# A change to a kernel

A Trainium2 kernel in raw Bass. Each change is traced through the code before it is run; then its result is given, and at the end why.

## The inputs

From the reference program:

~~~python
D_MODEL = 1024
BATCH = 1
SEQ = 256
DEPTH = 1
D_MIX = D_MODEL
D_ATT = D_MIX // 2
ATT_HEAD_DIM = 64
ATT_HEADS = D_ATT // ATT_HEAD_DIM
D_MLSTM = D_MIX - D_ATT
MLSTM_HEADS = 4
MLSTM_HEAD_DIM = D_MLSTM // MLSTM_HEADS
IN_WIDTH = 3 * D_ATT + 4 * D_MLSTM + 2 * MLSTM_HEADS
MOBA_BLOCK = 256
MOBA_TOPK = 3
MOBA_Q_CHUNK = 32
ROPE_THETA = 10000.0
MLSTM_CHUNK = 128
CONV_WIDTH = 4
N_GROUPS = 4
EXPERTS_PER_GROUP = 8
N_EXPERTS = N_GROUPS * EXPERTS_PER_GROUP
TOP_K_EXPERTS = 2
D_EXPERT = 512
MOE_BLOCK_ROWS = 256
NORM_EPS = 1e-6
NEG_INF = -1e30
DEPTH_2 = 2
N_MEM = 256
EPS = 1e-6
SEQ_WIDTH = 2 * D_MODEL
XA_HEADS = 4
XA_HEAD_DIM = D_MODEL // XA_HEADS
XA_WIDTH = XA_HEADS * XA_HEAD_DIM
MIX_WIDTH = SEQ_WIDTH + XA_WIDTH
GLA_HEADS = 4
GLA_DK = (D_MODEL // 2) // GLA_HEADS
GLA_DV = SEQ_WIDTH // GLA_HEADS
GLA_RANK = 16
GLA_TAU = 16.0
GLA_CHUNK = 64
S5_GROUP = 16
S5_GROUPS = SEQ_WIDTH // S5_GROUP
S5_STATE = 64
S5_CHUNK = 128
S5_DT_MIN = 1e-3
S5_DT_MAX = 1e-1
def setup_inputs(seed=0):
    out = dict(first_inputs(seed))
    for name, value in second_inputs(seed + 1).items():
        if name != "x":
            out[name + "_2"] = value
    return out
def setup_inputs(seed=0):
    import zlib
    import numpy as np
    out = dict(_drawn_inputs(seed))
    spreads = {}
    factors = {'norm1_g': 5.428,
     'conv_b': 8.0,
     'attn_out_g': 7.101,
     'mlstm_out_g': 8.0,
     'norm2_g': 3.912,
     'b_rg': 8.0,
     'b_re': 7.808,
     'norm_w_2': 3.109,
     'mem_norm_w_2': 8.0,
     'gla_gate_bias_2': 2.916,
     'gla_out_norm_w_2': 6.811,
     's5_lam_re_2': 200.0,
     's5_b_glu_2': 64.0,
     'final_norm_w_2': 22.489,
     's5_lam_im_2': 25.304,
     's5_log_step_2': 27.68,
     's5_b_re_2': 35.664,
     's5_b_im_2': 35.544,
     's5_c_re_2': 35.08,
     's5_c_im_2': 35.136}
    for name, (base, spread) in spreads.items():
        noise = np.random.default_rng([zlib.crc32(name.encode()), seed]).standard_normal(out[name].shape)
        drawn = base * np.exp(spread * noise) if base else spread * noise
        out[name] = jnp.asarray(drawn.astype(out[name].dtype))
    for name, factor in factors.items():
        out[name] = (out[name] * factor).astype(out[name].dtype)
    return out
~~~

## The kernel

This version passes the check below. Parts that the changes do not touch are left out, as marked.

~~~python
from contextlib import ExitStack
import numpy as np
import concourse.bass as bass
from concourse import mybir
F32 = mybir.dt.float32
F32R = mybir.dt.float32r
BF16 = mybir.dt.bfloat16
I32 = mybir.dt.int32
U32 = mybir.dt.uint32
ALU = mybir.AluOpType
ACT = mybir.ActivationFunctionType
AX = mybir.AxisListType.X
P = 128
TOK = 256
TT = TOK // P
D = 1024
KD = D // P
# ... lines 18 to 23 left out
TWO_PI = 2.0 * np.pi
# ... lines 25 to 27 left out
ROUND = 12582912.0
# ... lines 29 to 35 left out
T_GLA = T_END_FIRST + 1
# ... lines 37 to 52 left out
N_FIRST_CONST = CONSTS["minus_half"][1]
MIX_CONSTS, N_MIX_CONST = layout(("causal", 512), ("causal_t", 128), ("inv_freq", 32), ("one_hot4", 512))
# ... lines 55 to 68 stand in the diff
class Core:
    def __init__(self, nc, ctx, dram):
        self.nc, self.ctx, self.dram = nc, ctx, dram
# ... lines 72 to 78 left out
        self.sin = self.sb("sin", [P, TT, 32])
        self.cos = self.sb("cos", [P, TT, 32])
        self.mod = self.sb("mod", [P, 32])
        self.ps = ctx.enter_context(nc.psum_tensor("ps", [P, 8, 512], F32))
        self.stage_sems = None
        self.landed = [self.sem(f"weights_landed_{j}") for j in range(RING)]
        self.tile_done = self.sem("tile_done")
# ... lines 86 to 88 left out
    def sem(self, name):
        if self.stage_sems is None:
            return self.ctx.enter_context(self.nc.semaphore(name))
        self.stage_sems.append(self.nc.alloc_semaphore(name))
        return self.stage_sems[-1]
# ... lines 94 to 103 left out
    def col(self, name, i=0, n=1):
        a = COLS[name][0] + i
        return self.cols[:, a:a + n]
    def hold_rows(self, names, ctx):
        self.row_base, end = ROWS[names[0]][0], ROWS[names[-1]][1]
        self.rows = self.sb(f"rows_{names[0]}", [P, end - self.row_base], ctx=ctx)
        return self.rows[:], self.dram["rows"][self.row_base:end].partition_broadcast(P)
    def row(self, name):
        a, b = ROWS[name]
        return self.rows[:, a - self.row_base:b - self.row_base]
# ... lines 114 to 118 left out
def bc(ap, axis, n):
    ap = ap.unsqueeze(axis)
    shape = list(ap.shape)
    shape[axis] = n
    return ap.broadcast_to(shape)
# ... lines 124 to 149 left out
def range_reduce(dve, r, n, ang):
    dve.tensor_scalar(n, ang, 1.0 / TWO_PI, ROUND, ALU.mult, ALU.add)
    dve.drain()
    dve.tensor_scalar(n, n, -ROUND, None, ALU.add)
    dve.drain()
    dve.scalar_tensor_tensor(out=r, in0=n, scalar=-TWO_PI_A, in1=ang, op0=ALU.mult, op1=ALU.add)
    dve.drain()
    dve.scalar_tensor_tensor(out=r, in0=n, scalar=-TWO_PI_B, in1=r, op0=ALU.mult, op1=ALU.add)
    dve.drain()
    dve.scalar_tensor_tensor(out=r, in0=n, scalar=-TWO_PI_C, in1=r, op0=ALU.mult, op1=ALU.add)
    dve.drain()
    return dve.tensor_scalar(r, r, PI, -PI, ALU.min, ALU.max)
def quarter_turn(dve, r, n, angle):
    dve.tensor_scalar(n, angle, PI / 2, -TWO_PI, ALU.is_gt, ALU.mult)
    dve.tensor_scalar(r, angle, float(np.pi / 2), None, ALU.add)
    dve.drain()
    dve.tensor_tensor(r, r, n, ALU.add)
    dve.drain()
    return dve.tensor_scalar(r, r, PI, -PI, ALU.min, ALU.max)
# ... lines 169 to 190 left out
        return self.piece_done, sum(self.tile(q) is None for q, _o in self.pieces[:self.at[p] + 1])
# ... lines 192 to 224 left out
        last = pe.matmul(banks.bank(p)[:, f:f + 1], part[:, f * P:(f + 1) * P], k.c("quarters")[:, 0:1],
                         start=True, stop=True)
# ... lines 227 to 233 left out
def stage_mix(k, a):
    nc, d = k.nc, k.dram
    with ExitStack() as ctx:
# ... lines 237 to 256 left out
        ang, red, redc, turns = (r1[:, 1024 + 64 * i:1088 + 64 * i].rearrange("p (t n) -> p t n", t=TT) for i in range(4))
        t4 = r2[0:4, :].rearrange("p (i t) -> p i t", i=8)
# ... lines 259 to 286 left out
        fm = lambda b0, n: k.ps[:, b0:b0 + n, :].rearrange("p b (f t) -> p (b f) t", f=2)
# ... lines 288 to 291 left out
        quarter = lambda i, h: k.ps[:, i + h // 2, 256 * (h % 2):256 * (h % 2) + 129]
        qT = lambda h, t: qk_mT[:, h, 3 + t * P:3 + (t + 1) * P]
        kT = lambda h, t: qk_mT[:, 4 + h, 3 + t * P:3 + (t + 1) * P]
        with nc.Block() as block:
# ... lines 296 to 502 left out
            def _(act):
# ... lines 504 to 524 left out
                for f in range(6, 8):
                    last = act.activation(k.hT[:, f, :], fm(0, 4)[:, f, :], ACT.Identity, bias=k.mod[:, f:f + 1],
                                          scale=k.mod[:, 8 + f:9 + f])
# ... lines 528 to 549 left out
                def exp(hp):
                    act.wait_ge(masked, hp + 1)
                    for h in range(2):
                        for t in range(TT):
                            i = 2 * h + t
                            last = act.activation(scores[:, hp % 2, h, t, :], scores[:, hp % 2, h, t, :], ACT.Exp,
                                                  bias=mx[:, hp, i:i + 1], accum_out=rs[:, hp, i:i + 1])
# ... lines 557 to 720 left out
                    last = dve.tensor_scalar(k.memT[:, f, :], fm(0, 4)[:, f, :], k.col("mem_norm_w", f), None, ALU.mult)
# ... lines 722 to 886 left out
        last = act.activation(k.hT[:, f, t * P:(t + 1) * P], a["turned_x"](t)[:, f, :], ACT.Identity,
                              bias=k.mod[:, 16 + f:17 + f], scale=k.mod[:, 24 + f:25 + f])
# ... lines 889 to 891 left out
        last = dve.tensor_scalar(k.hT[:, f, t * P:(t + 1) * P], a["turned_x"](t)[:, f, :], k.mod[:, 24 + f:25 + f],
                                 k.mod[:, 16 + f:17 + f], ALU.mult, ALU.add)
# ... lines 894 to 919 left out
        last = dve.tensor_scalar(a["selw"][:, b, t, :], k.c("iota32"), a["rank"][:, t, e], a["comb"][:, t, e],
                                 ALU.is_equal, ALU.mult)
    last.then_inc(a["sel_ready"], 1)
def route_programs(k, a, ctx):
    sb = lambda name, s, dt=F32: k.sb(name, s, dt, ctx=ctx)
    w_router, b_router, by_expert = a["w_router"], a["b_router"], sb("logits_turned", [36, TOK])
# ... lines 926 to 952 left out
    def tensor(pe):
# ... lines 954 to 977 left out
        for t in range(TT):
            for n in range(2):
                rows = slice(64 * n, 64 * n + 64)
# ... lines 981 to 996 left out
    def vector(dve):
        def take_row(m):
            row = k.row("b_g2")[:, 512 * (m - 10):512 * (m - 9)]
# ... lines 1000 to 1298 left out
def stage_first_end(k, a):
    with ExitStack() as ctx:
# ... lines 1301 to 1303 left out
        x_ready, xg_ready, summed, rstd_ready, scaled, turned, half_done, vm_out = (
# ... lines 1305 to 1381 left out
def first_block(k, a):
    with ExitStack() as ctx:
        rows = k.hold_rows(("b_g1", "b_g2"), ctx)
# ... lines 1385 to 1411 left out
        a["parts_in"] = [k.sem(f"mem_part_in_{b}") for b in range(2)]
# ... lines 1413 to 1417 left out
class Strassen:
    PLACE = {"p1": (0, 0), "p6": (0, 1), "p5": (1, 0), "p7": (1, 1), "p4": (2, 0), "p3": (3, 0), "p2": (3, 1)}
    PRODUCTS = ("p1", "p6", "p5", "p7", "p4", "p3", "p2")
    def __init__(self, k, name, first, weight_sums, fresh):
        self.k, self.first, self.weight_sums, self.fresh = k, first, weight_sums, fresh
        self.weights_ready = k.sem(f"{name}_weights_ready")
# ... lines 1424 to 1426 left out
    def sum_weights(self, eng, i):
        n = self.first + i
        b11, b12, b21, b22 = self.weights_of(i)
        t1, t2, t4 = self.weight_sums[i % 2]
        self.k.wait_tile(eng, n)
        if i >= self.fresh:
            eng.wait_ge(self.k.tile_done, n - 1)
        eng.tensor_tensor(t1, b12, b11, ALU.subtract)
        eng.drain()
# ... lines 1436 to 1442 stand in the diff
        s1, s2, s3, s4 = row_sums
        t1, t2, t4 = self.weight_sums[i % 2]
        return {"p1": (a11, b11), "p2": (a12, b21), "p3": (s4, b22), "p4": (a22, t4), "p5": (s1, t1), "p6": (s2, t2),
# ... lines 1446 to 1455 left out
class GateTiles(Strassen):
    def __init__(self, k, rows, row_sums, weight_sums, ctx):
        super().__init__(k, "glu", T_GLU, weight_sums, 2)
        self.rows, self.row_sums = rows, row_sums
        self.rows_ready, self.bank_done, self.bank_read, self.gate_summed = (
            k.sem(f"glu_{n}") for n in ("rows_ready", "bank_done", "bank_read", "summed"))
# ... lines 1462 to 1467 left out
    def dve_rows(self, dve, r):
        dve_row_sums(dve, self.rows_of(r), self.row_sums[r]).then_inc(self.rows_ready, 1)
    def pe_tile(self, pe, i):
# ... lines 1471 to 1473 left out
        pe.wait_ge(self.weights_ready, i + 1)
        factors = self.factors(i, self.rows_of(r), self.row_sums[r])
        for p in self.PRODUCTS:
# ... lines 1477 to 1479 left out
            rows, w = factors[p]
# ... lines 1481 to 1518 left out
class TokenTiles(Strassen):
    def __init__(self, k, name, first, src, row_sums, weight_sums, quarters, spare):
# ... lines 1521 to 1528 stand in the diff
        return self.k.ps[:, 6 + bank, TOK * h:TOK * h + TOK]
    def dve_rows(self, dve):
        dve_row_sums(dve, self.rows_of(), self.row_sums).then_inc(self.rows_ready, 1)
    def pe_products(self, pe, i, bank, products, start):
        factors = self.factors(i, self.rows_of(), self.row_sums)
        for h, p in enumerate(products):
            rows, w = factors[p]
            for kk in range(4):
                last = pe.matmul(self.ps(bank, h), rows[:, kk, :], w[:, kk, :], start=(start and h == 0 and kk == 0),
                                 stop=(kk == 3), skip_group_check=True)
        return last
# ... lines 1540 to 1546 stand in the diff
        if i > 1:
# ... lines 1548 to 1554 left out
    def act_p1(self, act, i):
        act.wait_ge(self.part_done, 3 * i - 2)
        act.activation(self.one, self.ps(0, 0), ACT.Copy).then_inc(self.p1_out, 1)
    def act_c11(self, act, i):
        act.wait_ge(self.part_done, 3 * i)
        act.activation(self.quarters(i)[0], self.ps(0, 0), ACT.Copy).then_inc(self.c11_out, 1)
    def dve_u2(self, dve, i):
        dve.wait_ge(self.p1_out, i)
        dve.tensor_tensor(self.two, self.one, self.ps(0, 1), ALU.add).then_inc(self.u2_out, 1)
        dve.drain()
    def dve_c22(self, dve, i):
        dve.wait_ge(self.part_done, 3 * i - 1)
        dve.tensor_tensor(self.three, self.two, self.ps(1, 0), ALU.add)
        dve.drain()
        dve.tensor_tensor(self.quarters(i)[3], self.three, self.ps(1, 1), ALU.add).then_inc(self.c22_out, 1)
    def dve_rest(self, dve, i):
        _c11, c12, c21, _c22 = self.quarters(i)
        dve.wait_ge(self.k.tile_done, self.first + i + 1)
        dve.tensor_tensor(c21, self.two, self.ps(1, 0), ALU.add)
# ... lines 1574 to 1579 stand in the diff
        factors = self.factors(i, self.rows_of(), self.row_sums)
        for h, p in enumerate(products):
            rows, w = factors[p]
# ... lines 1583 to 1587 left out
class OutProjection(Strassen):
    def __init__(self, k, name, first, zT, bases, row_sums, weight_sums, ctx, fresh=2, sq=None):
        super().__init__(k, f"{name}_out", first, weight_sums, fresh)
        self.zT, self.bases, self.order = zT, bases, OUT_ORDER[name]
        self.row_sums = row_sums
        self.rows_ready = [k.sem(f"{name}_out_rows_ready_{kb}") for kb in range(3)]
        self.bank_done = k.sem(f"{name}_out_bank_done")
        self.added = k.sem(f"{name}_out_added")
        self.summed = k.sem(f"{name}_out_squared")
# ... lines 1597 to 1599 left out
        self.rstd = k.sb(f"{name}_out_rstd", [P, TT], ctx=ctx)
        self.rstd_ready = k.sem(f"{name}_out_rstd_ready")
# ... lines 1602 to 1612 left out
    def dve_rows(self, dve, kb):
        dve_row_sums(dve, self.rows_of(kb), self.sums_of(kb)).then_inc(self.rows_ready[kb], 1)
    def pe_tile(self, pe, i, products=Strassen.PRODUCTS):
# ... lines 1616 to 1621 left out
        for p in products:
            rows, w = factors[p]
# ... lines 1624 to 1669 left out
    def pool_rstd(self, pool):
# ... lines 1671 to 1673 left out
        for j, t in enumerate((1, 0)):
# ... lines 1675 to 1678 left out
            pool.tensor_tensor(out=r, in0=r, in1=self.k.c("minus_half")[:, 0:1], op=ALU.pow).then_inc(self.rstd_ready, 1)
def stage_gla_layer(k, a):
# ... lines 1681 to 1687 stand in the diff
        g, lg = state[:, 0:2, :], state[:, 2:4, :]
        att = eq[:].rearrange("p t n -> p (t n)").rearrange("p (i n) -> p i n", i=8)
        endT = sb("k_end_turned", [P, 4, TT, 64])
        decay, ss, rstd, junk = sb("decay", [P, 16]), sb("o_ss", [P, 8]), sb("o_rstd", [P, 8]), sb("o_sq", [P, 512])
# ... lines 1692 to 1695 left out
        lr, li, ls, th, red, redc, t1, t2, ar, ai = (sb(f"s5_{x}", [P, 64]) for x in (
            "lam_re", "lam_im", "log_step", "th", "red", "redc", "t1", "t2", "ar", "ai"))
        ab, ab_T = sb("s5_ab", [P, 2, 64]), sb("s5_ab_rows_sb", [P, P])
        xn, zT = v[:, :, 0:1024], a["zT"]
# ... lines 1700 to 1703 left out
        c_ready, coef_ready = k.sem("s5_c_ready"), k.sem("s5_coef_ready")
        c_in, c_out = [k.sem(f"s5_c_in_{h}") for h in range(3)], [k.sem(f"s5_c_out_{b}") for b in range(4)]
# ... lines 1706 to 1724 left out
        late = FeatureTiles(k, "gla_fm", T_GLA + 9, k.hT, tiles.row_sums, (large[3:6], large[0:3]),
                            lambda i: [late_dst[i][:, 2 * h:2 * h + 2, t * P:(t + 1) * P] for t in range(TT) for h in range(2)],
                            (halves(junk[:, 0:TOK]), halves(junk[:, TOK:]), halves(out.part[:])))
        late.rows_ready = tiles.rows_ready
# ... lines 1729 to 1739 stand in the diff
                               "s5_ab_copied", "s5_ab_out", "s5_norm_scaled", "s5_norm_turned"))
        keys_done, keys_out = k.sem("s5_keys_half_done"), k.sem("s5_keys_out")
        two = lambda b: k.ps[:, b:b + 2, :]
        fm = lambda x: x.rearrange("p b (f t) -> p (b f) t", f=2)
        lo, hi = k.ps[:, 0:4, :], k.ps[:, 4:8, :]
# ... lines 1745 to 1747 left out
        TM_END, N_LATE = 10, 4
# ... lines 1749 to 1757 left out
        with k.nc.Block() as block:
            @block.sync
            def _(sp):
# ... lines 1761 to 1765 left out
                sp.dma_start(*rows).then_inc(low_in, 16)
# ... lines 1767 to 1781 left out
            def _(pe):
# ... lines 1783 to 1910 left out
                last.then_inc(p_turned, 1)
                out.pe_tile(pe, 1, out.PRODUCTS[1:3])
                pe.wait_ge(pT_ready, 1)
# ... lines 1914 to 1920 left out
                pe.wait_ge(z_ready, 3)
                out.pe_tile(pe, 3)
                out.pe_tile(pe, 4)
                pe.wait_ge(ab_ready, 1)
# ... lines 1925 to 1941 left out
            def _(act):
                def silu(i):
# ... lines 1944 to 1949 stand in the diff
                    act.activation(late_dst[i], late_dst[i], ACT.Silu).then_inc(z_silu, 1)
                tiles.act_p1(act, 1)
                act.wait_ge(abs_ready, 1)
                act.activation(lg, lg, ACT.Exp, scale=-1.0)
                act.drain()
                act.activation(lg, lg, ACT.Ln, bias=1.0).then_inc(log_ready, 1)
# ... lines 1956 to 1961 left out
                act.activation(decay[:], k.ps[:, 0, 0:16], ACT.Exp).then_inc(exp_done, 1)
# ... lines 1963 to 1974 left out
                for i in range(6, TM_END):
                    silu(i)
                    if i < 8:
# ... lines 1978 to 1994 stand in the diff
                    late.act_p1(act, i)
                    late.act_c11(act, i)
                act.wait_ge(max_ready, 1)
# ... lines 1998 to 2000 left out
                last.then_inc(xa_exp_done, 1)
# ... lines 2002 to 2007 left out
                act.activation(ab_T[:], k.ps[:, 0, 0:P], ACT.Copy).then_inc(ab_copied, 1)
# ... lines 2009 to 2011 left out
                for i, (bank, sem, value) in enumerate(((1, keys_done, 1), (4, k.tile_done, T_S5 + 1))):
                    act.wait_ge(sem, value)
                    act.activation(kmT[:, 2 * i:2 * i + 2, :], k.ps[:, bank, :].rearrange("p (f t) -> p f t", f=2),
                                   ACT.Copy).then_inc(keys_out, 1)
            @block.gpsimd
            def _(pool):
                for i in range(1, TM_END):
# ... lines 2019 to 2025 stand in the diff
                    pool.wait_ge(c_in[0 if q < 8 else q // 4 - 1], 16)
# ... lines 2027 to 2040 left out
            def _(dve):
# ... lines 2042 to 2051 left out
                dve.tensor_tensor(g, two(0), bc(k.row("gla_bias"), 1, TT), ALU.add)
# ... lines 2053 to 2076 left out
                dve.tensor_copy(kT[:], fm(two(2))).then_inc(qkT_ready, 1)
# ... lines 2078 to 2100 left out
                tiles.dve_c22(dve, 6)
                dve.wait_ge(o_ready, 1)
                dve.tensor_copy(v[:, 0, :].rearrange("p (h e) -> p h e", h=4), lo).then_inc(tile_out, 1)
# ... lines 2104 to 2144 stand in the diff
                dve.tensor_tensor(t1[:], lr[:], lr[:], ALU.mult)
                dve.tensor_tensor(t2[:], li[:], li[:], ALU.mult)
                dve.drain()
                dve.sem_inc(ab_ready, 1)
                dve.tensor_tensor(a["decay"][:], a["decay"][:], a["decay"][:], ALU.mult)
# ... lines 2150 to 2155 left out
                dve.tensor_tensor(redc[:], ab[:, 1, :], lr[:], ALU.mult)
                dve.tensor_tensor(t2[:], ar[:], li[:], ALU.mult)
                dve.drain()
# ... lines 2159 to 2169 stand in the diff
                dve.tensor_tensor(coef_im[:, :, 0, :], pairs(redc[:]), pairs(t1[:]), ALU.mult)
                dve.drain()
                dve.tensor_tensor(pairs(th[:]), coef_re[:, :, 0, :], pairs(ab[:, 0, :]), ALU.mult)
                dve.tensor_tensor(pairs(t2[:]), coef_im[:, :, 0, :], pairs(ab[:, 1, :]), ALU.mult)
                dve.tensor_tensor(pairs(red[:]), coef_re[:, :, 0, :], pairs(ab[:, 1, :]), ALU.mult)
                dve.tensor_tensor(pairs(redc[:]), coef_im[:, :, 0, :], pairs(ab[:, 0, :]), ALU.mult)
                dve.drain()
                dve.tensor_tensor(coef_re[:, :, 1, :], pairs(th[:]), pairs(t2[:]), ALU.subtract)
# ... lines 2178 to 2201 stand in the diff
                for i in range(8):
                    last = dve.tensor_scalar(p[:, i, :], p[:, i, :], rs[:, i:i + 1], None, ALU.mult)
                last.then_inc(p_ready, 1)
                dve.wait_ge(p_turned, 1)
                dve.tensor_copy(pT, t_ps).then_inc(pT_ready, 1)
# ... lines 2207 to 2210 left out
                dve.tensor_tensor(z, z, fm(hi), ALU.mult).then_inc(z_ready, 1)
# ... lines 2212 to 2218 left out
                for j, t in enumerate((1, 0)):
                    dve.wait_ge(out.rstd_ready, j + 1)
                    dve.tensor_scalar(xn[:, t, :], k.x[:, t, :], out.rstd[:, t:t + 1], None, ALU.mult).then_inc(s5_scaled, 1)
# ... lines 2222 to 2227 left out
def stage_s5_scan(k, a):
    with ExitStack() as ctx:
        sb = lambda name, s: k.sb(name, s, ctx=ctx)
        S = TOK // 2
# ... lines 2232 to 2234 left out
        skip, own = sb("skip", [P, P]), sb("pair_diag", [P, P])
        sin, cos = ([sb(f"s5_{x}{i}", [P, 4, S]) for i in range(2)] for x in ("sin", "cos"))
        z_re, z_im, t_re, t_im = (sb(f"s5_{x}", [P, 4, S]) for x in ("z_re", "z_im", "t_re", "t_im"))
# ... lines 2238 to 2246 stand in the diff
        u_of = lambda q: a["uT"][:, q, :].rearrange("p (c e) -> p e c", e=2)
        vr, vi = (k.ps[:, 0:4, c * S:(c + 1) * S] for c in range(2))
        dsts = [a["uT"][:, 4 * m:4 * m + 4, :] for m in range(4)] + [a["zT"][:, 4 * m:4 * m + 4, :] for m in range(6)]
# ... lines 2250 to 2256 left out
        with k.nc.Block() as block:
            @block.sync
            def _(sp):
# ... lines 2260 to 2275 left out
                sp.dma_start(own[:], k.dram["pair_diag"]).then_inc(own_in, 16)
# ... lines 2277 to 2298 left out
            def _(pe):
                def quarter(j):
                    i, f = j // 2, j % 2
                    m, h = T_S5_SCAN + i // 2, i % 2
                    if f == 0:
                        if h == 0:
                            k.wait_tile(pe, m)
                        if i >= 2:
                            pe.wait_ge(half_out, i - 1)
                    w, out = k.slot(m), half_bank(i)
                    for kk in range(KD):
                        last = pe.matmul(out[:, f, :], w[:, kk, (2 * h + f) * P:(2 * h + f + 1) * P], k.hT[:, kk, :],
                                         start=(kk == 0), stop=(kk == KD - 1))
                    if f:
                        last.then_inc(k.tile_done if h else half_done, 1)
                def bu(q):
# ... lines 2315 to 2317 left out
                    if q:
                        pe.wait_ge(bu_used, q)
                    for c in range(2):
                        for e, w in enumerate((ab, b_fm[:, q % 2])):
                            for j in range(4):
                                rows = slice(32 * j, 32 * j + 32)
                                last = pe.matmul(k.ps[:, j, c * S:(c + 1) * S], w[rows, c, :], u_of(q)[rows, e, :],
                                                 start=(e == 0), stop=(e == 1), skip_group_check=True)
                    last.then_inc(bu_done, 1)
                def skip_product(q):
# ... lines 2328 to 2335 left out
                    last.then_inc(skip_done, 1)
                def y(q):
                    pe.wait_ge(skip_ready, q + 1)
                    pe.wait_ge(rotated, q + 1)
# ... lines 2340 to 2347 left out
                for j in range(4):
                    quarter(j)
# ... lines 2350 to 2359 stand in the diff
                    for j in now[2:]:
                        quarter(j)
# ... lines 2362 to 2376 stand in the diff
                    act.activation(cos[b][:], sin[b][:], ACT.Abs)
                    act.drain()
                    act.activation(sin[b][:], sin[b][:], ACT.Sin, scale=6.2831845)
                    act.activation(cos[b][:], cos[b][:], ACT.Sin, scale=-6.2831845,
                                   bias=a["half_pi"][:]).then_inc(turn_ready, 1)
                def take(i):
# ... lines 2383 to 2396 stand in the diff
                        tables(q + 1)
                    for i in now[1:]:
# ... lines 2399 to 2405 stand in the diff
                    b = b_fm[:, q % 2]
                    for c in range(2):
                        pool.tensor_tensor(t_ab[:, c], b, bc(a_fm[:, q % 2, c, :], 1, 2), ALU.mult)
                    pool.drain()
# ... lines 2410 to 2425 stand in the diff
                        u_of(q), k.ps[:, 4 + q % 2, 0:TOK].rearrange("p (e c) -> p e c", e=2)))
                    dve.scalar_tensor_tensor(out=u, in0=u, in1=out, scalar=k.col("s5_d", q),
# ... lines 2428 to 2434 stand in the diff
                    e_re, e_im = x_re[:, b, :, 1:], x_im[:, b, :, 1:]
                    dve.wait_ge(turn_ready, q + 1)
                    dve.wait_ge(bu_done, q + 1)
                    dve.tensor_tensor(z_re[:], vr, cos[b][:], ALU.mult)
# ... lines 2439 to 2446 stand in the diff
                    dve.drain()
                    for j in range(4):
# ... lines 2449 to 2454 stand in the diff
                    dve.tensor_tensor(t_re[:], z_im[:], sin[b][:], ALU.mult)
                    dve.tensor_tensor(t_im[:], z_re[:], sin[b][:], ALU.mult)
                    dve.drain()
# ... lines 2458 to 2467 stand in the diff
    with ExitStack() as ctx:
        sb = lambda name, s: k.sb(name, s, ctx=ctx)
        sig, p, pT = sb("glu_sig", [P, 2, 4, TOK]), sb("xa1_p", [P, 8, TOK]), sb("xa1_pT", [P, 4, 2, TOK])
        mx, rs = sb("xa1_mx", [P, 8]), sb("xa1_rs", [P, 8])
        rows, rows_in = k.hold_rows(("final_norm",), ctx), k.sem("final_row_in")
        names = ("xa1_scored", "xa1_max_ready", "xa1_exp_done", "xa1_p_ready", "xa1_turned", "xa1_pT_ready", "xa1_out_done",
                 "y_gelu", "z_silu", "sig_ready", "z_ready", "xa1_z_ready", "sig_used", "stored", "normed", "gate_turned", "final_gained", "final_normed_act")
        (scored, max_ready, exp_done, p_ready, turned, pT_ready, out_done, y_gelu, z_silu, sig_ready, z_ready,
         xa_z_ready, sig_used, stored, normed, gate_turned, gained, act_normed) = (k.sem(n) for n in names)
        uT, zT = a["uT"], a["zT"]
# ... lines 2478 to 2491 left out
        with k.nc.Block() as block:
            @block.sync
            def _(sp):
                sp.dma_start(*rows).then_inc(rows_in, 16)
                stream(k, sp, T_GLU, T_END)
                for j, t in enumerate((1, 0)):
                    sp.wait_ge(act_normed, j + 1)
                    if t == 0:
                        sp.wait_ge(normed, 1)
# ... lines 2501 to 2549 left out
            def _(act):
# ... lines 2551 to 2559 left out
                for n in range(4):
# ... lines 2561 to 2563 left out
                    for f in range(4):
                        last = act.activation(sig[:, n % 2, f, :], gate_ps(n)[:, f, :], ACT.Sigmoid,
                                              bias=k.col("s5_b_glu", 4 * n + f))
# ... lines 2567 to 2636 left out
                    dve.tensor_tensor(by_gain[:, t, :], k.x[:, t, :], k.row("final_norm"), ALU.mult).then_inc(gained, 1)
# ... lines 2638 to 2645 left out
        a = {"zT": k.sb("zT", [P, 24, TOK], ctx=ctx), **mem}
# ... lines 2647 to 2712 left out
def kernel(**inputs):
# ... lines 2714 to 2716 left out
    def wide(w, rows=1024, width=512):
# ... lines 2718 to 2743 left out
    def by_feature(v, n):
        return v.reshape(n, P).T
    cols = np.zeros((P, N_COLS), np.float32)
    def put_col(name, value):
        a, b = COLS[name]
        cols[:value.shape[0], a:b] = value
# ... lines 2750 to 2752 left out
    put_col("norm1_g", by_feature(g["norm1_g"][0], 8))
    put_col("norm2_g", by_feature(g["norm2_g"][0], 8))
    put_col("conv_w", g["conv_w"][0].reshape(4, 8, P).transpose(2, 1, 0).reshape(P, 32))
# ... lines 2756 to 2766 stand in the diff
        "x": g["x"].reshape(TT, P, D).transpose(1, 0, 2), "mem": g["mem_2"].reshape(TT, P, D).transpose(1, 0, 2),
# ... lines 2768 to 2783 left out
~~~

## The check

Each version is built for the chip and then run in the instruction-level simulator with its race detector on. The run must end, and the outputs must be finite and agree with the reference within bounds. A version can fail by a data race, a semaphore race, a deadlock, NaN or inf, wrong values, a read of memory that it has not written, or a refusal by the build. The simulator fills memory that was never written with NaN and refuses most reads of bytes that still belong to an earlier tile.

## Change 1, to the kernel above

~~~diff
--- before.py
+++ after.py
@@ -55,14 +55,14 @@
 COLS = {}
 _at = 0
 for _name, _n in (("c", 8), ("b_ada", 32), ("norm1_g", 8), ("norm2_g", 8), ("conv_w", 32), ("conv_b", 8),
-                  ("norm_w_2", 16), ("mem_norm_w", 8), ("s5_d", 16), ("s5_b_glu", 16), ("b_gate", 2)):
+                  ("norm_w_2", 16), ("mem_norm_w", 8), ("gla_out_g", 4), ("s5_d", 16), ("s5_b_glu", 16), ("b_gate", 2)):
     COLS[_name] = (_at, _at + _n)
     _at += _n
 N_COLS = _at
 ROWS = {}
 _at = 0
 for _name, _n in (("b_g1", 1024), ("b_g2", 1024), ("attn_out_g", 512), ("mlstm_out_g", 512), ("norm_f_g", 1024),
-                  ("b_router", 36), ("gla_bias", 512), ("gla_out_g", 512), ("final_norm", 1024)):
+                  ("b_router", 36), ("gla_bias", 512), ("final_norm", 1024)):
     ROWS[_name] = (_at, _at + _n)
     _at += _n
 N_ROWS = _at
@@ -1436,7 +1436,9 @@
         eng.tensor_tensor(t2, b22, t1, ALU.subtract)
         eng.tensor_tensor(b12, b22, b12, ALU.subtract)
         eng.drain()
-        eng.tensor_tensor(t4, b21, t2, ALU.subtract).then_inc(self.weights_ready, 1)
+        eng.tensor_tensor(t4, b21, t2, ALU.subtract).then_inc(self.sums_of_tile(i)[0], 1)
+    def sums_of_tile(self, i):
+        return self.weights_ready, i + 1
     def factors(self, i, rows, row_sums):
         a11, a12, _a21, a22 = rows
         b11, t3, b21, b22 = self.weights_of(i)
@@ -1521,8 +1523,11 @@
         super().__init__(k, name, first, weight_sums, 3)
         self.src, self.row_sums, self.quarters = src, row_sums, quarters
         self.one, self.two, self.three = spare
+        self.late_weights_ready = k.sem(f"{name}_late_weights_ready")
         (self.rows_ready, self.part_done, self.p1_out, self.c11_out, self.u2_out, self.c22_out, self.rest_out) = (
             k.sem(f"{name}_{n}") for n in ("rows_ready", "part_done", "p1_out", "c11_out", "u2_out", "c22_out", "rest_out"))
+    def sums_of_tile(self, i):
+        return self.weights_ready, i
     def rows_of(self):
         return [self.src[:, 4 * j:4 * j + 4, t * P:(t + 1) * P] for t in range(TT) for j in range(2)]
     def ps(self, bank, h):
@@ -1540,7 +1545,7 @@
     def pe_first(self, pe, i):
         self.k.wait_tile(pe, self.first + i)
         pe.wait_ge(self.rows_ready, 1)
-        pe.wait_ge(self.weights_ready, i)
+        pe.wait_ge(*self.sums_of_tile(i))
         if i > 1:
             pe.wait_ge(self.c11_out, i - 1)
         self.pe_products(pe, i, 0, ("p1", "p6"), True).then_inc(self.part_done, 1)
@@ -1574,6 +1579,8 @@
         dve.tensor_tensor(c12, self.two, self.ps(1, 1), ALU.add).then_inc(self.rest_out, 1)
         dve.drain()
 class FeatureTiles(TokenTiles):
+    def sums_of_tile(self, i):
+        return (self.weights_ready, i) if i < 3 else (self.late_weights_ready, i - 2)
     def ps(self, bank, h):
         return super().ps(bank, h).rearrange("p (f t) -> p f t", f=2)
     def pe_products(self, pe, i, bank, products, start):
@@ -1681,7 +1688,7 @@
     with ExitStack() as ctx:
         sb = lambda n, s: k.sb(n, s, ctx=ctx)
         w_rank, w_up, rT = sb("w_rank", [P, KD, 16]), sb("w_up", [16, 512]), sb("rT", [16, TOK])
-        rows = k.hold_rows(("gla_bias", "gla_out_g"), ctx)
+        rows = k.hold_rows(("gla_bias",), ctx)
         xqT, kmT, vm = sb("gla_xqT", [P, 8, TOK]), a["kmT"], a["vm"]
         qk, v, qT, kT = sb("gla_qk", [P, TT, 1024]), sb("gla_v", [P, TT, 2048]), sb("qT", [P, 4, TOK]), sb("kT", [P, 4, TOK])
         state, eq, ek = sb("gate_state", [P, 4, 512]), sb("exp_q", [P, TT, 512]), sb("exp_k", [P, TT, 512])
@@ -1729,11 +1736,11 @@
         names = ("low_rank_in", "gla_half_done", "z_silu_done", "half_out_dve", "r_done", "rT_ready", "g_pre", "g_abs_ready",
                  "g_log_ready", "g_ready", "cum_done", "decay_exp_done", "decayed", "gla_turned", "gla_qkT_ready", "att_done",
                  "att_ready", "state_update_done", "state_ready", "o_tile_out", "o_ready", "o_copied", "o_summed",
-                 "o_rstd_ready", "o_gated", "o_turned", "gla_z_ready", "xa0_scored", "xa0_max_ready", "xa0_exp_done",
+                 "o_rstd_ready", "o_normed", "o_gated", "o_turned", "gla_z_ready", "xa0_scored", "xa0_max_ready", "xa0_exp_done",
                  "xa0_p_ready", "xa0_turned", "xa0_pT_ready", "xa0_out_done")
         (low_in, half_done, z_silu, out_dve, r_done, rT_ready, g_pre, abs_ready, log_ready, g_ready, cum_done, exp_done,
          dec_ready, turned, qkT_ready, att_done, att_ready, upd_done, state_ready, tile_out, o_ready, o_copied, summed,
-         rstd_ready, gated, o_turned, z_ready, scored, max_ready, xa_exp_done, p_ready, p_turned, pT_ready,
+         rstd_ready, normed, gated, o_turned, z_ready, scored, max_ready, xa_exp_done, p_ready, p_turned, pT_ready,
          xa_out) = (k.sem(n) for n in names)
         lam_in, dt_ready, args_ready, trig_ready, ab_ready, ab_turned, ab_copied, ab_out, s5_scaled, s5_turned = (
             k.sem(x) for x in ("lam_in", "dt_ready", "s5_args_ready", "s5_trig_ready", "s5_ab_ready", "s5_ab_turned",
@@ -1944,6 +1951,11 @@
                     act.wait_ge(tiles.rest_out, i)
                     act.drain()
                     act.activation(tm[i], tm[i], ACT.Silu).then_inc(z_silu, 1)
+                def act_normalise(t):
+                    act.wait_ge(rstd_ready, 1)
+                    for h in range(4):
+                        o, i = v[:, t, h * 512:(h + 1) * 512], 4 * t + h
+                        act.activation(o, o, ACT.Copy, scale=rstd[:, i:i + 1]).then_inc(normed, 1)
                 def late_silu(i):
                     act.wait_ge(late.rest_out, i)
                     act.drain()
@@ -1978,17 +1990,20 @@
                         tiles.act_c11(act, i + 2)
                     if i == 6:
                         tiles.act_p1(act, 9)
+                        act_normalise(0)
+                    if i == 7:
+                        act_normalise(1)
                 act.wait_ge(lam_in, 48)
                 act.activation(ls[:], ls[:], ACT.Exp).then_inc(dt_ready, 1)
                 late.act_p1(act, 1)
+                late.act_c11(act, 1)
+                late_silu(1)
+                late.act_p1(act, 2)
+                late.act_c11(act, 2)
                 act.wait_ge(args_ready, 1)
                 act.activation(a["decay"][:], a["decay"][:], ACT.Exp)
                 act.activation(ai[:], red[:], ACT.Sin)
                 act.activation(ar[:], redc[:], ACT.Sin).then_inc(trig_ready, 1)
-                late.act_c11(act, 1)
-                late_silu(1)
-                late.act_p1(act, 2)
-                late.act_c11(act, 2)
                 late_silu(2)
                 act.wait_ge(gated, 2)
                 for i in range(3, N_LATE + 1):
@@ -2019,7 +2034,7 @@
                     tiles.sum_weights(pool, i)
                 pool.wait_ge(summed, 8)
                 rsqrt_mean(k, pool, rstd[:], ss[:], 512).then_inc(rstd_ready, 1)
-                for i in range(1, N_LATE + 1):
+                for i in range(1, 3):
                     late.sum_weights(pool, i)
                 pool.wait_ge(coef_ready, 1)
                 for q in range(16):
@@ -2104,41 +2119,54 @@
                 tiles.dve_rest(dve, 6)
                 dve.wait_ge(o_ready, 2)
                 dve.tensor_copy(v[:, 1, :].rearrange("p (h e) -> p h e", h=4), lo).then_inc(o_copied, 1)
-                def normalise(t):
-                    for h in range(4):
-                        o = v[:, t, h * 512:(h + 1) * 512]
-                        i = 4 * t + h
-                        dve.scalar_tensor_tensor(out=o, in0=o, scalar=rstd[:, i:i + 1], in1=k.row("gla_out_g"),
-                                                 op0=ALU.mult, op1=ALU.mult)
                 for i in (7, 8):
                     tiles.dve_u2(dve, i)
                     tiles.dve_c22(dve, i)
                     tiles.dve_rest(dve, i)
                 tiles.dve_u2(dve, 9)
                 tiles.dve_c22(dve, 9)
-                dve.wait_ge(rstd_ready, 1)
-                normalise(0)
                 tiles.dve_rest(dve, 9)
-                normalise(1)
                 late.dve_u2(dve, 1)
-                dve.wait_ge(dt_ready, 1)
-                dve.tensor_tensor(a["decay"][:], lr[:], ls[:], ALU.mult)
-                dve.tensor_tensor(th[:], li[:], ls[:], ALU.mult)
-                dve.drain()
-                range_reduce(dve, red[:], t1[:], th[:])
-                dve.drain()
-                dve.tensor_scalar(a["turns"][:], red[:], 1.0 / TWO_PI, None, ALU.mult)
-                quarter_turn(dve, redc[:], t1[:], red[:]).then_inc(args_ready, 1)
-                dve.drain()
                 late.dve_c22(dve, 1)
                 for m in range(4):
                     o = v[:, :, m * 512:(m + 1) * 512]
                     dve.wait_ge(z_silu, m + 1)
+                    dve.wait_ge(normed, 8)
                     last = dve.tensor_tensor(o, o, z_tm[m], ALU.mult)
                     if m % 2:
                         last.then_inc(gated, 1)
                 dve.drain()
                 late.dve_rest(dve, 1)
+                def take_turned(r):
+                    dve.wait_ge(o_turned, KD * (r + 1))
+                    for f in range(2):
+                        last = dve.tensor_tensor(zT[:, 8 * r + 4 * f:8 * r + 4 * f + 4, :], fm(lo)[:, 4 * f:4 * f + 4, :],
+                                                 bc(k.col("gla_out_g", 0, 4), 2, TOK), ALU.mult)
+                    last.then_inc(z_ready, 1)
+                    dve.drain()
+                take_turned(0)
+                late.sum_weights(dve, 3)
+                late.dve_u2(dve, 2)
+                late.dve_c22(dve, 2)
+                dve.wait_ge(dt_ready, 1)
+                dve.tensor_tensor(a["decay"][:], lr[:], ls[:], ALU.mult)
+                dve.tensor_tensor(th[:], li[:], ls[:], ALU.mult)
+                dve.drain()
+                range_reduce(dve, red[:], t1[:], th[:])
+                dve.drain()
+                dve.tensor_scalar(a["turns"][:], red[:], 1.0 / TWO_PI, None, ALU.mult)
+                quarter_turn(dve, redc[:], t1[:], red[:]).then_inc(args_ready, 1)
+                dve.drain()
+                take_turned(1)
+                late.dve_rest(dve, 2)
+                late.sum_weights(dve, 4)
+                late.dve_u2(dve, 3)
+                late.dve_c22(dve, 3)
+                out.dve_rows(dve, 0)
+                late.dve_rest(dve, 3)
+                out.sum_weights(dve, 0)
+                late.dve_u2(dve, 4)
+                late.dve_c22(dve, 4)
                 dve.wait_ge(trig_ready, 1)
                 dve.tensor_tensor(ab[:, 0, :], ar[:], a["decay"][:], ALU.mult)
                 dve.tensor_tensor(ab[:, 1, :], ai[:], a["decay"][:], ALU.mult)
@@ -2159,11 +2187,6 @@
                 dve.tensor_tensor(th[:], th[:], red[:], ALU.add)
                 dve.tensor_tensor(redc[:], redc[:], t2[:], ALU.subtract)
                 dve.drain()
-                late.dve_u2(dve, 2)
-                dve.wait_ge(o_turned, KD)
-                dve.tensor_copy(zT[:, 0:8, :], fm(lo)).then_inc(z_ready, 1)
-                dve.drain()
-                late.dve_c22(dve, 2)
                 pairs = lambda x: x.rearrange("p (q j) -> p q j", j=4)
                 coef_re, coef_im = a["coef"][:, 0], a["coef"][:, 1]
                 dve.tensor_tensor(coef_re[:, :, 0, :], pairs(th[:]), pairs(t1[:]), ALU.mult)
@@ -2178,24 +2201,13 @@
                 dve.tensor_tensor(coef_im[:, :, 1, :], pairs(red[:]), pairs(redc[:]), ALU.add)
                 dve.drain()
                 dve.tensor_scalar(a["coef"][:, 2:4], a["coef"][:, 0:2], -1.0, None, ALU.mult).then_inc(coef_ready, 1)
-                dve.wait_ge(o_turned, 2 * KD)
-                dve.tensor_copy(zT[:, 8:16, :], fm(lo)).then_inc(z_ready, 1)
-                dve.drain()
-                late.dve_rest(dve, 2)
-                out.dve_rows(dve, 0)
-                late.dve_u2(dve, 3)
-                out.dve_rows(dve, 1)
-                late.dve_c22(dve, 3)
-                late.dve_rest(dve, 3)
-                out.sum_weights(dve, 0)
-                late.dve_u2(dve, 4)
-                late.dve_c22(dve, 4)
                 late.dve_rest(dve, 4)
                 out.sum_weights(dve, 1)
                 dve.wait_ge(scored, 1)
                 dve.tensor_reduce(mx[:], s_ps[:], AX, ALU.max)
                 dve.drain()
                 dve.tensor_scalar(mx[:], mx[:], -1.0 / 16.0, None, ALU.mult).then_inc(max_ready, 1)
+                out.dve_rows(dve, 1)
                 dve.wait_ge(xa_exp_done, 1)
                 dve.reciprocal(rs[:], rs[:])
                 dve.drain()
@@ -2238,9 +2250,9 @@
         x_re, x_im = (sb(f"s5_{x}", [P, 2, 4, S + 1]) for x in ("x_re", "x_im"))
         b_in, bs_in = ([k.sem(f"s5_{x}_in_{i}") for i in range(2)] for x in ("b", "b_by_state"))
         cb_in, kv_in = [k.sem(f"s5_c_bar_in_{i}") for i in range(3)], k.sem("s5_kv_in")
-        names = ("own_in", "ab_bar_ready", "bu_done", "bu_used", "n_ready", "frac_ready", "turn_ready",
+        names = ("own_in", "ab_bar_ready", "bu_done", "bu_used", "angle_ready", "frac_ready", "turn_ready",
                  "table_used", "rotated", "skip_done", "skip_ready", "y_done", "y_out", "first_half_done", "half_out")
-        (own_in, ab_ready, bu_done, bu_used, n_ready, frac_ready, turn_ready, table_used, rotated, skip_done,
+        (own_in, ab_ready, bu_done, bu_used, angle_ready, frac_ready, turn_ready, table_used, rotated, skip_done,
          skip_ready, y_done, y_out, half_done, half_out) = (k.sem(f"s5_{x}") for x in names)
         N = 16
         even = k.c("iota256").rearrange("p (c e) -> p e c", e=2)[:, 0, :]
@@ -2350,10 +2362,10 @@
                 bu(0)
                 for q in range(N):
                     now = quarters_of[q]
-                    for j in now[:2]:
-                        quarter(j)
+                    quarter(now[0])
                     if q:
                         y(q - 1)
+                    quarter(now[1])
                     if q < N - 1:
                         bu(q + 1)
                     skip_product(q)
@@ -2362,15 +2374,16 @@
                 y(N - 1)
             @block.scalar
             def _(act):
-                def numbers(q):
+                def angles(q):
                     b = q % 2
                     if q >= 2:
                         act.wait_ge(table_used, q - 1)
                     for j in range(4):
-                        act.activation(sin[b][:, j, :], even, ACT.Copy, scale=a["turns"][:, 4 * q + j:4 * q + j + 1],
-                                       bias=ROUND)
+                        turns = a["turns"][:, 4 * q + j:4 * q + j + 1]
+                        act.activation(sin[b][:, j, :], even, ACT.Copy, scale=turns, bias=ROUND)
+                        act.activation(cos[b][:, j, :], even, ACT.Copy, scale=turns)
                     act.drain()
-                    act.activation(sin[b][:], sin[b][:], ACT.Copy, bias=-ROUND).then_inc(n_ready, 1)
+                    act.activation(sin[b][:], sin[b][:], ACT.Copy, bias=-ROUND).then_inc(angle_ready, 1)
                 def tables(q):
                     b = q % 2
                     act.wait_ge(frac_ready, q + 1)
@@ -2383,14 +2396,14 @@
                     act.wait_ge(k.tile_done if i % 2 else half_done, T_S5_SCAN + i // 2 + 1 if i % 2 else i // 2 + 1)
                     d = dsts[i // 2]
                     act.activation(d[:, 2 * (i % 2):2 * (i % 2) + 2, :], half_bank(i), ACT.Copy).then_inc(half_out, 1)
-                numbers(0)
+                angles(0)
                 tables(0)
                 take(0)
                 take(1)
                 for q in range(N):
                     now = halves_of[q]
                     if q < N - 1:
-                        numbers(q + 1)
+                        angles(q + 1)
                     for i in now[:1]:
                         take(i)
                     if q < N - 1:
@@ -2399,7 +2412,14 @@
                         take(i)
             @block.gpsimd
             def _(pool):
+                def fraction(q):
+                    b = q % 2
+                    pool.wait_ge(angle_ready, q + 1)
+                    pool.tensor_tensor(sin[b][:], cos[b][:], sin[b][:], ALU.subtract).then_inc(frac_ready, 1)
+                fraction(0)
                 for q in range(N):
+                    if q >= 2:
+                        fraction(q - 1)
                     if q:
                         pool.wait_ge(bu_done, q)
                     pool.wait_ge(b_in[q % 2], 80 * (q // 2 + 1))
@@ -2410,16 +2430,9 @@
                     pool.tensor_tensor(ab[:, 0, :], t_ab[:, 0, 0, :], t_ab[:, 1, 1, :], ALU.subtract)
                     pool.tensor_tensor(ab[:, 1, :], t_ab[:, 0, 1, :], t_ab[:, 1, 0, :], ALU.add).then_inc(ab_ready, 1)
                     pool.drain()
+                fraction(N - 1)
             @block.vector
             def _(dve):
-                def fraction(q):
-                    b = q % 2
-                    dve.wait_ge(n_ready, q + 1)
-                    for j in range(4):
-                        last = dve.scalar_tensor_tensor(out=sin[b][:, j, :], in0=even,
-                                                        scalar=a["turns"][:, 4 * q + j:4 * q + j + 1], in1=sin[b][:, j, :],
-                                                        op0=ALU.mult, op1=ALU.subtract)
-                    last.then_inc(frac_ready, 1)
                 def take_y(q):
                     dve.wait_ge(y_done, q + 1)
                     u, out = (x.rearrange("p e c -> p c e") for x in (
@@ -2428,7 +2441,6 @@
                                              op0=ALU.mult, op1=ALU.add).then_inc(y_out, 1)
                 dve.memset(x_re[:, :, :, 0:1], 0.0)
                 dve.memset(x_im[:, :, :, 0:1], 0.0)
-                fraction(0)
                 dve.wait_ge(own_in, 16)
                 for q in range(N):
                     b = q % 2
@@ -2439,8 +2451,6 @@
                     dve.tensor_tensor(z_im[:], vi, cos[b][:], ALU.mult)
                     dve.tensor_tensor(t_re[:], vi, sin[b][:], ALU.mult)
                     dve.tensor_tensor(t_im[:], vr, sin[b][:], ALU.mult).then_inc(bu_used, 1)
-                    if q < N - 1:
-                        fraction(q + 1)
                     dve.drain()
                     dve.tensor_tensor(z_re[:], z_re[:], t_re[:], ALU.add)
                     dve.tensor_tensor(z_im[:], z_im[:], t_im[:], ALU.subtract)
@@ -2449,6 +2459,10 @@
                         d = a["decay"][:, 4 * q + j:4 * q + j + 1].broadcast_to([P, S])
                         dve.tensor_tensor_scan(z_re[:, j, :], d, z_re[:, j, :], 0.0, ALU.mult, ALU.add)
                         dve.tensor_tensor_scan(z_im[:, j, :], d, z_im[:, j, :], 0.0, ALU.mult, ALU.add)
+                    dve.wait_ge(skip_done, q + 1)
+                    if q:
+                        take_y(q - 1)
+                    dve.tensor_tensor(skip[:], k.ps[:, 4 + b, 2 * S:3 * S], own[:], ALU.mult).then_inc(skip_ready, 1)
                     dve.drain()
                     dve.tensor_tensor(e_re, z_re[:], cos[b][:], ALU.mult)
                     dve.tensor_tensor(e_im, z_im[:], cos[b][:], ALU.mult)
@@ -2458,10 +2472,6 @@
                     dve.sem_inc(table_used, 1)
                     dve.tensor_tensor(e_re, e_re, t_re[:], ALU.subtract)
                     dve.tensor_tensor(e_im, e_im, t_im[:], ALU.add).then_inc(rotated, 1)
-                    dve.wait_ge(skip_done, q + 1)
-                    if q:
-                        take_y(q - 1)
-                    dve.tensor_tensor(skip[:], k.ps[:, 4 + b, 2 * S:3 * S], own[:], ALU.mult).then_inc(skip_ready, 1)
                     dve.drain()
                 take_y(N - 1)
 def stage_s5_out(k, a, out_dram):
@@ -2756,11 +2766,12 @@
     put_col("conv_b", by_feature(g["conv_b"][0], 8))
     put_col("norm_w_2", by_feature(g["norm_w_2"], 16))
     put_col("mem_norm_w", by_feature(g["mem_norm_w_2"], 8))
+    put_col("gla_out_g", by_feature(g["gla_out_norm_w_2"][0], 4))
     put_col("s5_d", by_feature(g["s5_d_2"][0], 16))
     put_col("s5_b_glu", by_feature(g["s5_b_glu_2"][0], 16))
     put_col("b_gate", g["b_gate"][0].reshape(2, 4).T)
     rows = np.concatenate([b_ada[2], b_ada[5], g["attn_out_g"][0], g["mlstm_out_g"][0], g["norm_f_g"], g["b_rg"][0],
-                           g["b_re"][0], g["gla_gate_bias_2"][0], g["gla_out_norm_w_2"][0], g["final_norm_w_2"]])
+                           g["b_re"][0], g["gla_gate_bias_2"][0], g["final_norm_w_2"]])
     arrays = {
         "weights": weights, "experts": experts, "mem_quarters": mem_quarters, "cols": cols, "rows": rows, **constants(),
         "positions": g["positions"].reshape(TT, P).T,
~~~

### Trace

1. Inventory of the diff.
 - COLS gains `gla_out_g` (4 columns); ROWS loses its 512 entries.
 - `sum_weights` and `pe_first` take their semaphore from `sums_of_tile`; `FeatureTiles` moves tiles 3 and up to `late_weights_ready`.
 - `hold_rows(("gla_bias",))`; new semaphore `normed`.
 - ACT: `act_normalise(0/1)` in place on `v`; late tiles 1 and 2 move ahead of the `args_ready` work.
 - Pool: late weight sums only for tiles 1 and 2.
 - DVE in the GLA stage: `normalise` removed, gating waits on `normed`, `take_turned` scales by the gain, late tiles, S5 arguments, `out.dve_rows` and sums reordered.
 - Scan: `angles` fills sin and cos; `fraction` moves to Pool; the skip block moves before rotation; PE runs `quarter(now[1])` after `y(q-1)`.
 - Host: `put_col` and `rows` concatenation follow.

2. Layout of the gain. `by_feature(g["gla_out_norm_w_2"][0], 4)` turns 512 values into [128, 4], so column c holds features 128c to 128c+127. `rows` drops the same vector between `gla_bias` and `final_norm`, matching ROWS. Does the turned data meet the right column? `take_turned(r)` covers blocks 8r+4f to 8r+4f+3; a head is 512 features, so each f is one head, and `bc(k.col(...,0,4), 2, TOK)` is [P,4,256]. Destination and `fm(lo)[:, 4f:4f+4, :]` have that shape. Gain and gate are both multiplicative, so applying the gain after the gate and transpose gives the same product. Only one input is PSUM, which the Trainium skill's "PSUM — Partial Sum Buffer" requires of VectorE. This closes.

3. Weight-sum semaphores. The base returns `(weights_ready, i+1)`, used for `[0]`, while gate tiles still wait for i+1. TokenTiles: PE waits for i, as before. Late tiles: i=1,2 give values 1,2 from Pool; i=3,4 give `late_weights_ready` 1,2 from DVE. Can one wait be met by two engines? No: each has a single producer. Pool issues `range(1, 3)`, DVE issues 3 and 4, so all four exist.

4. Scratch reuse. Tile 3 writes `weight_sums[1]`, last read by PE for tile 1. `i >= fresh` (3) applies, so DVE waits `tile_done` ≥ T_GLA+9+3-1, which includes late tile 1. `late.dve_rest(dve, 1)` already waited for the same value. Tile 4 waits for late tile 2, after `late.dve_rest(dve, 2)`. No self-block and no overwrite. `out.sum_weights(0)` still follows rest(3), and `out.sum_weights(1)` still follows rest(4).

5. Normalisation on ACT. Who writes `v` and `rstd` first? DVE copies `v[:,0]` and `v[:,1]`, `summed` reaches 8, and Pool then increments `rstd_ready`, for which `act_normalise` waits. The summing lines are partly omitted, but the printed ACT loop over 6..9 contains none. The old DVE waited for `rstd_ready` before `dve_rest(9)`, which ACT's `silu(9)` needs, so any ACT summing must precede that silu, and the loop is fully printed; it lies before the loop. At i=6 ACT issues `act_p1(9)` before waiting, so PE and DVE can proceed with tile 9, while Pool's sum for tile 9 needs its own weight tile landed and, of the earlier tiles, tile 7 only. At i=7, c11(9) precedes `act_normalise(1)`. Increments total 2 × 4 = 8; gating waits for `normed` 8 before its first in-place multiply. Both passes over `v` are ordered.

6. The per-partition scale operand on `ACT.Copy` is the form already used with `scale=a["turns"][...]`; the engine's affine takes [128,1] operands according to the Trainium skill's "ScalarE: Activation LUTs".

7. Late sequence, first trip. ACT: dt_ready, p1(1), c11(1), silu(1). DVE: u2(1), c22(1), gating, rest(1). Gating needs `z_silu` 4, already issued by tiles 6..9. rest(1) releases silu(1), then ACT reaches p1(2). DVE meanwhile waits `o_turned` 8 before u2(2). Could PE need u2(2) before those turns? The PE body is omitted. The old DVE did u2(2) first, so that order alone does not exclude it; old c22(2) came after the turns, so at least the final part of tile 2 is not before them if it reuses bank 1 only after `c22_out`. This remains a small open risk, not a finding.

8. Middle trip. u2(2), c22(2), then DVE waits dt_ready (already given) and produces `args_ready`. ACT asks for it only after c11(2), which depends on tile 2's parts and not on later DVE work. `take_turned(1)` precedes rest(2), as `o_turned` 16 did before. ACT's `silu(2)` follows rest(2), while `trig_ready` is issued before it. DVE consumes `trig_ready` after c22(4); ACT has p1(3) and p1(4) after silu(2) and gated 2, so no circle closes.

9. S5 temporaries. `red` and `redc` are read by ACT before `trig_ready`, and DVE rewrites them only after that wait. The decay product is drained before its Exp. Coefficients complete before `coef_ready`, for which Pool waits after two weight sums. `out.dve_rows(1)` now comes after `scored`; whether PE uses rows 1 before scoring is in omitted lines, so it stays open. `out.dve_rows(0)` reads zT 0:8, written and drained.

10. Scan tables. ACT writes sin with ROUND and cos with the plain product, drains, subtracts ROUND, increments `angle_ready`. Pool waits q+1 and computes cos minus sin, the same fraction as before. ACT overwrites cos only after `frac_ready`. Reusing the pair waits `table_used` q-1, raised after the rotation reads. No read of unwritten cos occurs: q=0 fills all four j.

11. Pool counts. fraction(0); q=2..15 give fractions 1..14; after the loop comes 15. Total 16. For tables(1), Pool must pass its iteration 1, needing `bu_done` 1 from bu(0), which PE issues before its loop. For tables(q+1), it must pass iteration q+1, needing `bu_done` q+1, the same point at which the old DVE fraction was issued. Last: tables(15) needs bu(14), issued in PE trip 13.

12. Skip block before rotation. Does `skip_done` q+1 depend on rotated q+1? PE trip q is quarter, y(q-1), quarter, bu(q+1), skip(q). y(q-1) needs rotated q, from the previous DVE trip. bu(q+1) needs `bu_used` q+1, incremented before the scans, and `ab_ready` q+2, whose Pool trip needs fraction(q) only. So skip(q) is reachable. take_y(q-1) waits `y_done` q, already issued before skip(q), and also protects `skip` from overwrite while PE reads it. x_re of parity b was released by take_y(q-2) in the previous trip.

13. ACT's angles(q+1) waits `table_used` q, which now needs skip(q-1) and therefore the quarters of PE trip q-1. Those need earlier halves taken; ACT has completed its takes through trip q-1. The exact lists are omitted. `now[1]` needs at least two entries per trip: 48 quarters minus 4 leaves 44 over 16 trips, so an even spread gives two or three.

14. Weighing. No certain fault was found. Open points are the omitted PE order around `o_turned`, rows 1, and the quarter lists; all would show as a hang or build error. The riskiest new access is Pool's read of cos and in-place write of sin, closed by `pool.wait_ge(angle_ready, q + 1)` and `act.wait_ge(frac_ready, q + 1)`. The forecast is a pass.

Verdict before the run: it passes the check (chance of passing: 80 in 100).

### Result

The version passed the check. It also gave the right result on a Trainium2 chip.

## Why change 1 passed

A near version failed with a semaphore race:

~~~text
SemaphoreRace: DVE (I-6603) increments semaphore 129:gla_fm_weights_ready from 2 to 3 and is not ordered after PE (I-5479)'s wait for it >= 2, which can be met by Pool (I-6253) (incremented it to 2) and also by this update: on hardware the wait may pass after either.
~~~

From that version to this one:

~~~diff
--- before.py
+++ after.py
@@ -1437,5 +1437,7 @@
         eng.tensor_tensor(b12, b22, b12, ALU.subtract)
         eng.drain()
-        eng.tensor_tensor(t4, b21, t2, ALU.subtract).then_inc(self.weights_ready, 1)
+        eng.tensor_tensor(t4, b21, t2, ALU.subtract).then_inc(self.sums_of_tile(i)[0], 1)
+    def sums_of_tile(self, i):
+        return self.weights_ready, i + 1
     def factors(self, i, rows, row_sums):
         a11, a12, _a21, a22 = rows
@@ -1522,6 +1524,9 @@
         self.src, self.row_sums, self.quarters = src, row_sums, quarters
         self.one, self.two, self.three = spare
+        self.late_weights_ready = k.sem(f"{name}_late_weights_ready")
         (self.rows_ready, self.part_done, self.p1_out, self.c11_out, self.u2_out, self.c22_out, self.rest_out) = (
             k.sem(f"{name}_{n}") for n in ("rows_ready", "part_done", "p1_out", "c11_out", "u2_out", "c22_out", "rest_out"))
+    def sums_of_tile(self, i):
+        return self.weights_ready, i
     def rows_of(self):
         return [self.src[:, 4 * j:4 * j + 4, t * P:(t + 1) * P] for t in range(TT) for j in range(2)]
@@ -1541,5 +1546,5 @@
         self.k.wait_tile(pe, self.first + i)
         pe.wait_ge(self.rows_ready, 1)
-        pe.wait_ge(self.weights_ready, i)
+        pe.wait_ge(*self.sums_of_tile(i))
         if i > 1:
             pe.wait_ge(self.c11_out, i - 1)
@@ -1575,4 +1580,6 @@
         dve.drain()
 class FeatureTiles(TokenTiles):
+    def sums_of_tile(self, i):
+        return (self.weights_ready, i) if i < 3 else (self.late_weights_ready, i - 2)
     def ps(self, bank, h):
         return super().ps(bank, h).rearrange("p (f t) -> p f t", f=2)
~~~

The easiest break lies in the late tiles' weight sums. Pool now runs `for i in range(1, 3):`, while DVE runs `late.sum_weights(dve, 3)` and `late.sum_weights(dve, 4)`. Inside `sum_weights`, DVE's sum for tile 3 waits for its own weight tile to land (`self.k.wait_tile(eng, n)`) and for `tile_done` at n - 1, which means late tile 1 is finished. Nothing orders it after Pool's sum for tile 2, nor after PE's wait for that sum.

The near version put both engines' increments on `gla_fm_weights_ready`. Its message names the DVE increment from 2 to 3 and PE's wait for >= 2, which Pool or DVE can meet. From the code, a reading of 2 could then mean Pool's first sum plus DVE's, so PE could read tile 2's sums before Pool wrote them (not run on a chip).

This version keeps it right with `return (self.weights_ready, i) if i < 3 else (self.late_weights_ready, i - 2)`, used by both `sum_weights` and `pe_first`. Pool alone raises the first semaphore to 2 and DVE alone raises the second to 2, so each threshold names one tile. The deciding rule, that a wait must not be met by an increment ordered neither after it nor after the increments that it counts, agrees with the message. PE's tile order stands partly on left-out lines; the pass shows no deadlock there.

The trace in hindsight. Step 3 decided it: "each has a single producer", with values 1,2 from Pool and 1,2 from DVE. Step 14 ranked Pool's in-place fraction as riskiest instead, though the near run failed on the semaphore of step 3.

Step 12 is false in "whose Pool trip needs fraction(q) only": trip q+1 also waits for `bu_done` q+1 and for `b_in`. Both can be met, so the conclusion stands.

Steps 5, 7, 9, 12 and 13 rested partly on left-out lines: the square sums, PE's order around `o_turned`, its use of rows 1, the `ab_ready` wait and the quarter lists. The simulator pass settles these for the simulator: no hang or race arose. The separate chip run gave the right result.

To carry over. When part of a counted producer's work moves to a second engine, check whether its increments can meet a wait meant for the first engine's; if nothing orders them, look for a separate semaphore with the wait counts renumbered.
